# A change to a kernel

A Trainium2 kernel in Tile for eight cores. Each change is traced through the code before it is run; then its result is given, and at the end why.

## The inputs

From the reference program:

~~~python
D_MODEL = 1024
BATCH = 1
SEQ = 512
DEPTH = 1
D_PLE = 256
EPS = 1e-6
GLA_HEADS = 4
GLA_DK = 64
GLA_DV = 128
GLA_LOWRANK = 16
GLA_TAU = 16.0
GLA_CHUNK = 64
GLA_QK = GLA_HEADS * GLA_DK
GLA_V = GLA_HEADS * GLA_DV
CONV_WIDTH = D_MODEL // 2
CONV_K = 3
D_MIX = GLA_V + CONV_WIDTH
IN_SPLIT_SIZES = (GLA_QK, GLA_QK, GLA_V, GLA_V, GLA_LOWRANK, CONV_WIDTH, CONV_WIDTH, CONV_WIDTH)
D_IN = sum(IN_SPLIT_SIZES)
IN_SPLIT_POINTS = tuple(int(c) for c in np.cumsum(IN_SPLIT_SIZES)[:-1])
N_GROUPS = 4
EXPERTS_PER_GROUP = 4
N_EXPERTS = N_GROUPS * EXPERTS_PER_GROUP
TOP_K = 2
D_EXPERT = D_MODEL // 2
kernel_name = "hymba_gla_shortconv_hiermoe_ple"
_drawn_inputs = setup_float32
def setup_float32(seed: int = 0) -> dict:
    key = jax.random.key(0)
    ks = jax.random.split(key, 24)
    f32 = jnp.float32
    def nrm(k, shape, scale):
        return jax.random.normal(k, shape, f32) * scale
    def gain(k, shape):
        return 1.0 + 0.02 * jax.random.normal(k, shape, f32)
    L = DEPTH
    return {
        "x": nrm(ks[0], (BATCH, SEQ, D_MODEL), 1.0),
        "p": nrm(ks[1], (DEPTH, BATCH, SEQ, D_PLE), 1.0),
        "g_mix": gain(ks[2], (L, D_MODEL)),
        "w_in": nrm(ks[3], (L, D_MODEL, D_IN), D_MODEL ** -0.5),
        "w_gla_gate": nrm(ks[4], (L, GLA_LOWRANK, GLA_QK), GLA_LOWRANK ** -0.5),
        "b_gla_gate": nrm(ks[5], (L, GLA_QK), 0.1),
        "g_gla_out": gain(ks[6], (L, GLA_DV)),
        "w_conv": nrm(ks[7], (L, CONV_K, CONV_WIDTH), CONV_K ** -0.5),
        "w_out": nrm(ks[8], (L, D_MIX, D_MODEL), D_MIX ** -0.5),
        "g_moe": gain(ks[9], (L, D_MODEL)),
        "w_group": nrm(ks[10], (L, D_MODEL, N_GROUPS), D_MODEL ** -0.5),
        "b_group": nrm(ks[11], (L, N_GROUPS), 0.01),
        "w_router": nrm(ks[12], (L, D_MODEL, N_EXPERTS), D_MODEL ** -0.5),
        "b_router": nrm(ks[13], (L, N_EXPERTS), 0.01),
        "w_exp_gate": nrm(ks[14], (L, N_EXPERTS, D_MODEL, D_EXPERT), D_MODEL ** -0.5),
        "w_exp_up": nrm(ks[15], (L, N_EXPERTS, D_MODEL, D_EXPERT), D_MODEL ** -0.5),
        "w_exp_down": nrm(ks[16], (L, N_EXPERTS, D_EXPERT, D_MODEL), D_EXPERT ** -0.5),
        "g_ple": gain(ks[17], (L, D_MODEL)),
        "w_ple_gate": nrm(ks[18], (L, D_MODEL, D_MODEL), D_MODEL ** -0.5),
        "w_ple_proj": nrm(ks[19], (L, D_PLE, D_MODEL), D_PLE ** -0.5),
        "g_final": gain(ks[20], (D_MODEL,)),
    }
def setup_float32(seed=0):
    import zlib
    import numpy as np
    out = dict(_drawn_inputs(seed))
    spreads = {}
    factors = {'b_gla_gate': 2.73,
     'g_gla_out': 5.081,
     'g_moe': 3.58,
     'b_group': 4.377,
     'b_router': 8.0,
     'g_ple': 8.0,
     'g_final': 2.952}
    for name, (base, spread) in spreads.items():
        noise = np.random.default_rng([zlib.crc32(name.encode()), seed]).standard_normal(out[name].shape)
        drawn = base * np.exp(spread * noise) if base else spread * noise
        out[name] = __import__('jax').numpy.asarray(drawn.astype(out[name].dtype))
    for name, factor in factors.items():
        out[name] = (out[name] * factor).astype(out[name].dtype)
    return out
def setup_inputs():
    return {k: jnp.asarray(v).astype(jnp.bfloat16) for k, v in setup_float32(0).items()}
~~~

## The kernel

This version passes the check below. Parts that the changes do not touch are left out, as marked.

~~~python
import math
from concourse import bass, mybir
F32 = mybir.dt.float32
BF16 = mybir.dt.bfloat16
I32 = mybir.dt.int32
ALU = mybir.AluOpType
ACT = mybir.ActivationFunctionType
AX = mybir.AxisListType
GROUPS = [list(range(8))]
EPS = 1e-6
CAP = 128
def input_shard_spec():
    eight = ("core_a", "core_b", "hbm")
    return {
        "w_exp_gate": (None, eight, None, None),
        "w_exp_up": (None, eight, None, None),
        "w_exp_down": (None, eight, None, None),
    }
def kernel(tc, ins, outs):
    nc = tc.nc
    V, S, G, T, SP = nc.vector, nc.scalar, nc.gpsimd, nc.tensor, nc.sync
    out = outs[0][0]
    with tc.sbuf_pool(name="sb", bufs=1) as sb, tc.sbuf_pool(name="wk", bufs=2) as wk, \
            tc.psum_pool(name="pt", bufs=2) as pt, tc.psum_pool(name="pm", bufs=4) as pm, \
            tc.psum_pool(name="ps", bufs=1) as psm, tc.psum_pool(name="pw", bufs=1) as pw:
        shared = {"hall": "t8a", "allf": "t8a", "wcub": "t8b", "ob": "t8b", "hh": "t4a", "xg": "t4a",
                  "hl": "t4b", "yy": "t4b"}
        def tile(shape, dt, name):
            return sb.tile(shape, dt, name=name, tag=shared.get(name, name))
        def mmt(dt=F32, cols=512):
            return pm.tile([128, cols], dt, name="mm", tag="mm")
        def mst(dt=F32, cols=512):
            return psm.tile([128, cols], dt, name="ms", tag="ms")
        def after(ins_, before, why="order"):
            tc.add_manual_dep(ins_.ins, before.ins.name, NOSYNC, reason=why)
        def trt(dt=BF16, cols=1024):
            return pt.tile([128, cols], dt, name="tr", tag="tr")
        NOSYNC = mybir.DependencyInfo(mybir.DependencyClass.NoSync, mybir.DependencyReason.DATA)
# ... lines 39 to 44 left out
        scrap = pw.tile([128, 512], F32, name="scrap")
        def warm(n, after=None):
            for _ in range(n):
                w = T.matmul(scrap[:], lhsT=ones[:], rhs=hot[:], start=True, stop=True)
                if after is not None:
                    tc.add_manual_dep(w.ins, after.ins.name, NOSYNC, reason="in the wait behind this one")
            return w
        with tc.high_priority():
            spid = SP.partition_id()
            vpid = V.partition_id()
        S.preload_act_table_set("natural_log_exp_and_others")
        w0 = warm(4)
        x_dram = ins["x"][0]
        w_in = ins["w_in"][0].rearrange("(k p) f -> p k f", p=128)
        rows = tile([24, 128], BF16, "rows")
        rows2 = tile([5, 128], BF16, "rows2")
        S.dma_start(out=rows[0:8, :], in_=ins["g_mix"][0].rearrange("(k p) -> k p", p=128))
        S.dma_start(out=wa[:, :, 0:16], in_=w_in[:, :, 1536:1552])
        S.dma_start(out=rows[8:16, :], in_=ins["g_moe"][0].rearrange("(k p) -> k p", p=128))
        S.dma_start(out=rows[16:24, :], in_=ins["g_ple"][0].rearrange("(k p) -> k p", p=128))
        head_s = SP.snap(spid // 2, min_val=0, max_val=3)
        half_s = SP.snap(spid % 2, min_val=0, max_val=1)
        xt = tile([128, 2, 1024], BF16, "xt")
# ... lines 68 to 71 left out
        wcub = tile([128, 3, 8, 128], BF16, "wcub")
        wgate = tile([16, 64], BF16, "wgate")
# ... lines 74 to 87 left out
        xown = tile([128, 512], BF16, "xown")
# ... lines 89 to 91 left out
        gated = {}
        def load(event, dst, src):
            gated.setdefault(event, []).append(SP.dma_start(out=dst, in_=src))
        def fire(event, ins_):
            for d in gated.pop(event, ()):
                tc.add_manual_dep(d.ins, ins_.ins.name,
                                  mybir.DependencyInfo(mybir.DependencyClass.Sync, mybir.DependencyReason.DATA),
                                  reason="keep the DMA queues free for the exchange")
        wout = tile([128, 8, 1024], BF16, "wout")
        wo_src = ins["w_out"][0].rearrange("(k p) f -> p k f", p=128)
        gfin = tile([128, 512], BF16, "gfin")
# ... lines 103 to 106 left out
        wpg = tile([128, 8, 1024], BF16, "wpg")
# ... lines 108 to 138 left out
        idb = tile([128, 128], BF16, "idb")
        G.affine_select(out=idb[:], in_=ones[:], pattern=[[-1, 128]], compare_op=ALU.is_equal,
                        fill=0.0, base=0, channel_multiplier=1)
        idf = tile([128, 128], F32, "idf")
# ... lines 143 to 147 left out
        spread = tile([16, 4, 32], BF16, "spread")
        G.tensor_copy(spread[:], idb[0:16, 0:32].unsqueeze(1).broadcast_to([16, 4, 32]))
        causal = tile([128, 128], BF16, "causal")
        G.affine_select(out=causal[:], in_=ones[:], pattern=[[1, 128]], compare_op=ALU.is_ge,
                        fill=0.0, base=0, channel_multiplier=-1)
# ... lines 153 to 160 left out
        strict = tile([128, 128], BF16, "strict")
        G.affine_select(out=strict[:], in_=ones[:], pattern=[[1, 128]], compare_op=ALU.is_gt,
                        fill=0.0, base=0, channel_multiplier=-1)
        iota = tile([128, 128], F32, "iota")
        G.iota(iota[:], pattern=[[1, 128]], base=0, channel_multiplier=0,
               allow_small_or_imprecise_dtypes=True)
        eps_o = tile([128, 1], F32, "eps_o")
        G.memset(eps_o[:], 128 * EPS)
        eps_d = tile([128, 1], F32, "eps_d")
        G.memset(eps_d[:], 1024 * EPS)
        def rsqrt(dst, src, eps):
            V.tensor_scalar(dst, src, eps, None, ALU.add)
            G.tensor_tensor(dst, dst, mhalf[:, 0:dst.shape[1]], ALU.pow)
        def rsqrt_act(dst, src, eps):
            S.activation(dst, src, ACT.Ln, bias=eps[:])
            return S.activation(dst, dst, ACT.Exp, scale=-0.5)
        cps = mst(BF16, 1024)
        one = T.transpose(cps[:, 0:24], rows[:], idb[0:24, 0:24])
        after(one, w0)
        w0 = warm(5, one)
        cols = tile([128, 29], F32, "cols")
        V.tensor_copy(cols[:, 0:24], cps[:, 0:24])
        gmix, gmoe, gple = cols[:, 0:8], cols[:, 8:16], cols[:, 16:24]
        wcv, bz = cols[:, 24:27], cols[:, 27:28]
        gout = tile([128, 1], F32, "gout")
        rt = tile([128, 2], F32, "rt")
        sq0 = wk.tile([128, 1024], BF16, name="sq")
        S.activation(sq0[:], xt[:, 0], ACT.Square, accum_out=rt[:, 0:1])
        sq1 = wk.tile([128, 1024], BF16, name="sq")
        V.scalar_tensor_tensor(sq1[:], xt[:, 1], 1.0, xt[:, 1], ALU.mult, ALU.mult, accum_out=rt[:, 1:2])
        hh = tile([128, 8, 258], BF16, "hh")
        hl = tile([128, 8, 258], BF16, "hl")
        tpv = []
        for q in range(2):
            tpv.append(trt()[:].rearrange("p (k t) -> p k t", k=4))
            for k in range(4):
                for m in range(2):
                    one = T.transpose(tpv[q][:, k, m * 128:(m + 1) * 128],
                                xt[:, m, (q * 4 + k) * 128:(q * 4 + k + 1) * 128], idb[:])
                    if k == 0:
                        after(one, w0)
        order = [q * 4 + k for k in range(4) for q in range(2)]
        for kk in order:
            S.activation(hh[:, kk, 2:258], tpv[kk // 4][:, kk % 4], ACT.Copy, scale=gmix[:, kk:kk + 1])
            last_lo = V.scalar_tensor_tensor(hl[:, kk, 2:258], tpv[kk // 4][:, kk % 4], gmix[:, kk:kk + 1], hh[:, kk, 2:258],
                                   ALU.mult, ALU.subtract)
        hx = (hh, hl)
        tph = mst(BF16, 1024)
        T.transpose(tph[:, 0:16], xh[:], idb[0:16, 0:16])
        xhf = tile([128, 2, 8], F32, "xhf")
        one = V.tensor_copy(xhf[:], tph[:, 0:16].rearrange("p (t k) -> p t k", t=2))
        xhq = tile([128, 2, 8], F32, "xhq")
        G.tensor_tensor(xhq[:], xhf[:], xhf[:], ALU.mult)
        G.tensor_tensor(xhf[:], xhf[:], gmix.unsqueeze(1).broadcast_to([128, 2, 8]), ALU.mult)
        G.tensor_copy(hh[:, :, 0:2].rearrange("p k t -> p t k"), xhf[:])
        G.tensor_tensor(hl[:, :, 0:2].rearrange("p k t -> p t k"), xhf[:],
                        hh[:, :, 0:2].rearrange("p k t -> p t k"), ALU.subtract)
        after(V.tensor_scalar(rt[:], rt[:], 1024 * EPS, None, ALU.add), last_lo)
        G.tensor_tensor(rt[:], rt[:], mhalf[:], ALU.pow)
        V.tensor_scalar(rt[:], rt[:], 32.0, None, ALU.mult)
        dg = tile([128, 2, 128], F32, "dg")
        prb = mst()
        for m in range(2):
            V.tensor_scalar(dg[:, m], idf[:], rt[:, m:m + 1], None, ALU.mult)
            T.matmul(prb[:, m * 128:(m + 1) * 128], lhsT=onesq[:], rhs=dg[:, m], start=True, stop=True)
        rB = tile([128, 258], F32, "rB")
        S.copy(rB[:, 2:258], prb[:, 0:256])
        pa, pkq = mmt(), mmt()
        pc = [mmt(), mmt()]
        def step(t, i, kk, parts):
            first, last = t == 0 and i == 0, t == 1 and i == 7
            if "a" in parts:
                g = kk // 2
                T.matmul(pa[g * 32:(g + 1) * 32, 0:256], lhsT=wa[:, kk], rhs=hx[t][:, kk, 2:258],
                         start=(t == 0 and kk % 2 == 0), stop=(t == 1 and kk % 2 == 1), tile_position=(0, g * 32))
            if "k" in parts:
                T.matmul(pkq[:, 0:256], lhsT=wkq[:, kk], rhs=hx[t][:, kk, 2:258], start=first, stop=last)
            for n, part in enumerate("cu"):
                if part in parts:
                    T.matmul(pc[n][:, 0:258], lhsT=wcub[:, n, kk], rhs=hx[t][:, kk, 0:258], start=first, stop=last)
# ... lines 241 to 246 left out
        for i, kk in enumerate(order):
            step(0, i, kk, "u")
        for t in range(2):
            for i, kk in enumerate(order):
                step(t, i, kk, "a")
        for i, kk in enumerate(order):
            step(1, i, kk, "k")
        aT = tile([128, 256], F32, "aT")
        V.tensor_tensor(aT[:], pa[:, 0:256], rB[:, 2:258], ALU.mult)
        tpr = mst(BF16, 1024)
        T.transpose(tpr[:, 0:5], rows2[:], idb[0:5, 0:5])
        V.tensor_copy(cols[:, 24:29], tpr[:, 0:5])
        V.tensor_scalar(gout[:], cols[:, 28:29], math.sqrt(128.0), None, ALU.mult)
        prh = mst()
        T.matmul(prh[:, 0:16], lhsT=onesq[:], rhs=xhq[:].rearrange("p t k -> p (t k)"), start=True, stop=True)
        rh2 = tile([128, 2], F32, "rh2")
        V.tensor_reduce(out=rh2[:], in_=prh[:, 0:16].rearrange("p (t k) -> p t k", t=2), axis=AX.X, op=ALU.add)
        rsqrt(rh2[:], rh2[:], 1024 * EPS)
        V.tensor_scalar(rB[:, 0:2], rh2[:], 32.0, hm[:], ALU.mult, ALU.mult)
        pwg = mst()
        T.matmul(pwg[:, 0:128], lhsT=spread[:].rearrange("a c k -> a (c k)"),
                 rhs=wgate[:].unsqueeze(1).broadcast_to([16, 2, 64]), start=True, stop=True)
        wgf = tile([128, 128], F32, "wgf")
        V.tensor_copy(wgf[:], pwg[:, 0:128])
        for i, kk in enumerate(order):
            step(1, i, kk, "cu")
        pz = trt(F32, 512)
        T.matmul(pz[:, 0:256], lhsT=wgf[:], rhs=aT[:], start=True, stop=True)
        kq = tile([128, 4, 64], F32, "kq")
        V.tensor_tensor(kq[:].rearrange("p n t -> p (n t)"), pkq[:, 0:256], rB[:, 2:258], ALU.mult)
        pb = mmt()
        n = 0
        for t in range(2):
            for k in range(8):
                T.matmul(pb[:, 0:256], lhsT=wcub[:, 2, k], rhs=hx[t][:, k, 2:258], start=(n == 0), stop=(n == 15))
                n += 1
        pc.append(pb)
# ... lines 284 to 323 left out
        ryc = tile([128, 8, 2, 32], BF16, "ryc")
        ryg = tile([128, 8, 2, 32], BF16, "ryg")
        with tc.collective(replica_groups=GROUPS, shared_outs=[every[:], ryc[:], ryg[:]], sems=3) as cc:
# ... lines 327 to 341 left out
            inc = cc.remote_dma_broadcast_einops(
                ryc[:], yc[:].rearrange("p c (s i) -> p c s i", i=32), remote_sem=cc.sems[1],
                rearrange="R p c S i -> S p R c i")
            cc.wait_inc(cc.sems[1], inc, acquire=[ryc[:]])
            vg = tile([128, 2, 256], F32, "vg")
            v, gg = vg[:, :, 0:128], vg[:, :, 128:256]
# ... lines 348 to 388 left out
            cc.wait_inc(cc.sems[0], inc, acquire=[every[:]])
            po = [mmt() for m in range(2)]
            for m in range(2):
                one = T.matmul(po[m][:, 0:128], lhsT=sT[:, m], rhs=v[:, m], start=True, stop=False)
                after(one, pu_last)
            one = T.matmul(po[1][:, 0:128], lhsT=q2[:].rearrange("p n t -> p (n t)"), rhs=u0[:], start=False, stop=False)
            px = mmt()
            def outproj(g, ry, n):
                rya = ry[:].rearrange("p (a b) c i -> p a b c i", b=2)
                for c in range(2):
                    for a in range(4):
                        for h in range(2):
                            for b in range(2):
                                o = h * 64 + b * 32
                                last = T.matmul(px[o:o + 32, :], lhsT=rya[:, a, b, c, :], tile_position=(0, o),
                                                rhs=wout[:, g * 4 + a, h * 512:(h + 1) * 512],
                                                start=(n == 0), stop=(n == 15))
                        n += 1
                return last
            out1 = outproj(1, ryc, 0)
            tpp = mst(BF16, 1024)
            for k in range(2):
                T.transpose(tpp[:, k * 64:(k + 1) * 64], pown[:, k * 128:(k + 1) * 128], idb[0:64, 0:64])
            pT = tile([128, 2, 64], BF16, "pT")
            V.tensor_copy(pT[:], tpp[:, 0:128].rearrange("p (k n) -> p k n", k=2))
            gs = tile([128, 2, 128], F32, "gs")
            S.activation(gs[:], gg, ACT.Abs)
            S.activation(gs[:], gs[:], ACT.Exp, scale=-1.0)
            S.activation(gs[:], gs[:], ACT.Ln, bias=1.0)
            V.scalar_tensor_tensor(gs[:], gg, 0.0, gs[:], ALU.min, ALU.subtract)
# ... lines 419 to 426 left out
            for m in range(2):
                T.matmul(po[m][:, 0:128], lhsT=qs[:, 2 * m:2 * m + 2].rearrange("p n t -> p (n t)"), rhs=rs[:],
                         start=False, stop=True)
                S.activation(sqo[:, m], po[m][:, 0:128], ACT.Square, accum_out=ro[:, m:m + 1])
                V.tensor_tensor(yb[:, m], po[m][:, 0:128], gs[:, m], ALU.mult)
            rsqrt_act(ro[:], ro[:], eps_o)
            ty = trt(F32, 512)
            for m in range(2):
                V.tensor_scalar(yb[:, m], yb[:, m], ro[:, m:m + 1], None, ALU.mult)
                T.transpose(ty[:, m * 128:(m + 1) * 128], yb[:, m], idf[:])
            yg = tile([128, 2, 256], BF16, "yg")
            V.tensor_scalar(yg[:, 0], ty[:, 0:256], gout[:], None, ALU.mult)
            got = V.scalar_tensor_tensor(yg[:, 1], ty[:, 0:256], gout[:], yg[:, 0], ALU.mult, ALU.subtract)
            fire("y", got)
            inc = cc.remote_dma_broadcast_einops(
                ryg[:], yg[:].rearrange("p c (s i) -> p c s i", i=32), remote_sem=cc.sems[2],
                rearrange="R p c S i -> S p R c i")
            cc.wait_inc(cc.sems[2], inc, acquire=[ryg[:]])
        pair = tile([128, 128], F32, "pair")
        one = G.tensor_tensor(pair[:, 0:64], idf[:, 0:64], idf[:, 64:128], ALU.add)
        G.tensor_copy(pair[:, 64:128], pair[:, 0:64])
        fold = tile([128, 4, 64], BF16, "fold")
        G.memset(fold[:], 0.0)
        fold16 = tile([128, 16], F32, "fold16")
        one = V.tensor_reduce(out=fold16[:], in_=idf[:].rearrange("p (r i) -> p i r", i=16), axis=AX.X, op=ALU.add)
        after(one, got)
        for j in range(4):
            G.tensor_copy(fold[:, j, j * 16:(j + 1) * 16], fold16[:])
        outproj(0, ryg, 8)
        x1 = tile([128, 512], F32, "x1")
        V.tensor_tensor(x1[:], px[:], xown[:], ALU.add)
        def row_rstd(src, name, act=False):
            ssn = tile([128, 1], F32, name + "_s")
            sq = wk.tile([128, 1024], BF16, name="sq")
            S.activation(sq[:, 0:512], src, ACT.Square, accum_out=ssn[:])
            pr = trt(F32, 512)
            T.matmul(pr[:, 0:1], lhsT=pair[:], rhs=ssn[:], start=True, stop=True)
            r = tile([128, 1], F32, name + "_r")
            if act:
                rsqrt_act(r[:], pr[:, 0:1], eps_d)
            else:
                rsqrt(r[:], pr[:, 0:1], 1024 * EPS)
            return r
        wrf = tile([128, 8, 20], F32, "wrf")
        V.tensor_tensor(wrf[:], wrt[:], gmoe.unsqueeze(2).broadcast_to([128, 8, 20]), ALU.mult)
        V.tensor_scalar(wrf[:], wrf[:], 32.0, None, ALU.mult)
        px1 = trt(F32, 512)
        for c in range(4):
            T.transpose(px1[:, c * 128:(c + 1) * 128], x1[:, c * 128:(c + 1) * 128], idf[:])
        r1 = row_rstd(x1[:], "n1", act=True)
        hs = tile([128, 512], BF16, "hs")
        V.tensor_scalar(hs[:], x1[:], r1[:], 32.0, ALU.mult, ALU.mult)
        x1T = tile([128, 4, 128], F32, "x1T")
        S.copy(x1T[:], px1[:].rearrange("p (c n) -> p c n", c=4))
        hall = tile([128, 4, 1024], BF16, "hall")
        def route():
            plg = mmt()
            for h in range(2):
                for c in range(4):
                    last = T.matmul(plg[0:64, 0:20], lhsT=x1T[:, c, h * 64:(h + 1) * 64], rhs=wrf[:, h * 4 + c],
                             start=(h == 0 and c == 0), stop=(h == 1 and c == 3))
            warm(8, last)
            lg = tile([64, 20], F32, "lg")
            V.scalar_tensor_tensor(lg[:], plg[0:64, 0:20], r1[0:64, :], brt[:], ALU.mult, ALU.add)
            gm = tile([64, 1], F32, "gm")
            V.tensor_reduce(out=gm[:], in_=lg[:, 0:4], axis=AX.X, op=ALU.max)
            pen = tile([64, 4], F32, "pen")
            V.tensor_scalar(pen[:], lg[:, 0:4], gm[:], -1e30, ALU.is_lt, ALU.mult)
            ml = tile([64, 16], F32, "ml")
            V.tensor_tensor(ml[:].rearrange("p (g e) -> p g e", e=4), lg[:, 4:20].rearrange("p (g e) -> p g e", e=4),
                            pen[:].unsqueeze(2).broadcast_to([64, 4, 4]), ALU.add)
            top = tile([64, 8], F32, "top")
            V.max(top[:], ml[:])
            gd = tile([64, 20], F32, "gd")
            V.tensor_scalar(gd[:, 0:4], lg[:, 0:4], gm[:], None, ALU.subtract)
            V.tensor_scalar(gd[:, 4:20], ml[:], top[:, 0:1], None, ALU.subtract)
            ge = tile([64, 20], F32, "ge")
            last_exp = S.activation(ge[:], gd[:], ACT.Exp)
            gsum = tile([64, 2], F32, "gsum")
            V.tensor_reduce(out=gsum[:, 0:1], in_=ge[:, 0:4], axis=AX.X, op=ALU.add)
            comb = tile([64, 16], F32, "comb")
            V.scalar_tensor_tensor(comb[:], ml[:], top[:, 1:2], ge[:, 4:20], ALU.is_ge, ALU.mult, accum_out=gsum[:, 1:2])
            den = tile([64, 1], F32, "den")
            V.tensor_tensor(den[:], gsum[:, 0:1], gsum[:, 1:2], ALU.mult)
            V.reciprocal(den[:], den[:])
            fire("comb", V.tensor_scalar(comb[:], comb[:], den[:], None, ALU.mult))
            pre = S.preload_act_table_set("silu_and_others")
            tc.add_manual_dep(pre.ins, last_exp.ins.name,
                              mybir.DependencyInfo(mybir.DependencyClass.NoSync, mybir.DependencyReason.DATA),
                              reason="after the last exponential of the routing")
            return comb
        cmb = tile([128, 4, 2], F32, "cmb")
        with tc.collective(replica_groups=GROUPS, shared_outs=[hall[:], cmb[:]], sems=2) as cc:
# ... lines 520 to 529 left out
            cc.wait_inc(rc, incc, acquire=[cmb[:]])
            cc.wait_inc(rh, inc, acquire=[hall[:]])
        selz = tile([128, 14], BF16, "selz")
        G.memset(selz[:, 0:6], 0.0)
# ... lines 534 to 545 left out
        pos = tile([128, 8], F32, "pos")
        V.tensor_tensor(pos[:], ppos[:, 0:8], off[:], ALU.add)
        cnt = tile([1, 1], I32, "cnt")
        V.tensor_reduce(out=cnt[:], in_=pcnt[0:1, 0:2], axis=AX.X, op=ALU.max)
        ob = tile([128, 4, 1024], BF16, "ob")
        def experts(r):
            po_ = pos
            if r:
                po_ = tile([128, 8], F32, f"pos{r}")
                V.tensor_scalar(po_[:], pos[:], float(-CAP * r), None, ALU.add)
            P = tile([128, 4, 2, 128], BF16, "P")
            Pw = tile([128, 4, 2, 128], BF16, "Pw")
# ... lines 558 to 564 left out
            xg = tile([128, 8, 2, 128], BF16, "xg")
            for k in range(8):
                q = mmt()
                for j in range(4):
                    T.matmul(q[:, 0:256], lhsT=hall[:, j, k * 128:(k + 1) * 128],
                             rhs=P[:, j].rearrange("p e s -> p (e s)"), start=(j == 0), stop=(j == 3))
                d = xg[:, k].rearrange("p e s -> p (e s)")
                if k % 2 == 0:
                    S.activation(d, q[:, 0:256], ACT.Copy, scale=gmoe[:, k:k + 1])
                else:
                    V.tensor_scalar(d, q[:, 0:256], gmoe[:, k:k + 1], None, ALU.mult)
            PT = tile([128, 2, 4, 128], BF16, "PT")
            yy = tile([128, 2, 1024], BF16, "yy")
            hid = tile([128, 2, 4, 128], BF16, "hid")
            for e in range(2):
                for f in range(4):
                    fs = slice(f * 128, (f + 1) * 128)
                    qg = mmt()
                    qu = mmt()
                    for k in range(8):
                        T.matmul(qg[:, 0:128], lhsT=wg[:, e, k, fs], rhs=xg[:, k, e], start=(k == 0), stop=(k == 7))
                    for k in range(8):
                        T.matmul(qu[:, 0:128], lhsT=wu[:, e, k, fs], rhs=xg[:, k, e], start=(k == 0), stop=(k == 7))
                    sg = wk.tile([128, 128], F32, name="sg")
                    S.activation(sg[:], qg[:, 0:128], ACT.Silu)
                    V.tensor_tensor(hid[:, e, f], sg[:], qu[:, 0:128], ALU.mult)
            for e in range(2):
                tq = trt()
                for j in range(4):
                    T.transpose(tq[:, j * 128:(j + 1) * 128], Pw[:, j, e], idb[:])
                V.tensor_copy(PT[:, e], tq[:, 0:512].rearrange("p (j t) -> p j t", j=4))
            for e in range(2):
                for h in range(2):
                    q = mmt()
                    for f in range(4):
                        T.matmul(q[:], lhsT=hid[:, e, f], rhs=wd[:, e, f, h * 512:(h + 1) * 512],
                                 start=(f == 0), stop=(f == 3))
                    if h == 0:
                        S.copy(yy[:, e, 0:512], q[:])
                    else:
                        V.tensor_copy(yy[:, e, 512:1024], q[:])
            for j in range(4):
                for h in range(2):
                    q = mmt()
                    for e in range(2):
                        T.matmul(q[:], lhsT=PT[:, e, j], rhs=yy[:, e, h * 512:(h + 1) * 512],
                                 start=(e == 0), stop=(e == 1))
                    d = ob[:, j, h * 512:(h + 1) * 512]
                    if r:
                        V.tensor_tensor(d, q[:], d, ALU.add)
                    elif h == 0:
                        S.copy(d, q[:])
                    else:
                        V.tensor_copy(d, q[:])
        experts(0)
        for kk in range(8):
            V.tensor_scalar(wpg[:, kk], wpg[:, kk], gple[:, kk:kk + 1], None, ALU.mult)
        gf32 = tile([128, 512], F32, "gf32")
        G.tensor_scalar(gf32[:], gfin[:], 32.0, None, ALU.mult)
        nmax = nc.values_load(cnt[0:1, 0:1], min_val=0, max_val=512)
        with tc.If(nmax > CAP):
            for r in range(1, 4):
                experts(r)
        rj = [tile([128, 1024], BF16, f"rj{j}") for j in range(4)]
        with tc.collective(replica_groups=GROUPS, shared_outs=[t[:] for t in rj], sems=4) as cc:
            incs = []
            for j in range(4):
                incs.append(cc.remote_dma_broadcast_einops(
                    rj[j][:], ob[:, j], remote_sem=cc.sems[j], rearrange="R (S i) f -> S (R i) f", sizes={"i": 16}))
            for j in range(4):
                cc.wait_inc(cc.sems[j], incs[j], acquire=[rj[j][:]])
        ppp = mmt()
        for k in range(2):
            for h in range(2):
                T.matmul(ppp[h * 64:(h + 1) * 64, :], lhsT=pT[:, k], rhs=wpp[:, k, h * 512:(h + 1) * 512],
                         start=(k == 0), stop=(k == 1))
        pph = tile([128, 512], F32, "pph")
        S.activation(pph[:], ppp[:], ACT.Copy, scale=0.5)
        C2 = [slice(0, 256), slice(256, 512)]
        px2 = [mmt(), mmt()]
        for c in range(2):
            for h in range(2):
                T.matmul(px2[c][h * 64:(h + 1) * 64, 0:256], lhsT=idf[:, h * 64:(h + 1) * 64], rhs=x1[:, C2[c]],
                         start=True, stop=False)
        for j in range(4):
            for c in range(2):
# ... lines 651 to 666 left out
        for c in range(2):
            sq = wk.tile([128, 1024], BF16, name="sq")
# ... lines 669 to 676 left out
        x3 = tile([128, 512], F32, "x3")
        ss3 = tile([128, 2], F32, "ss3")
        x3g = tile([128, 512], F32, "x3g")
        for c in range(2):
            pgt = mmt()
            for kk in range(8):
                for h in range(2):
                    T.matmul(pgt[h * 64:(h + 1) * 64, 0:256], lhsT=x2T[:, kk % 4, (kk // 4) * 64:(kk // 4) * 64 + 64],
                             rhs=wpg[:, kk, h * 512 + c * 256:h * 512 + (c + 1) * 256], start=(kk == 0), stop=(kk == 7))
            last_tanh = S.activation(th[:, C2[c]], pgt[:, 0:256], ACT.Tanh, scale=r2s[:])
            V.scalar_tensor_tensor(th[:, C2[c]], th[:, C2[c]], 1.0, pph[:, C2[c]], ALU.add, ALU.mult)
            V.tensor_tensor(x3[:, C2[c]], th[:, C2[c]], px2[c][:, 0:256], ALU.add)
            sq = wk.tile([128, 1024], BF16, name="sq")
            V.scalar_tensor_tensor(sq[:, 0:256], x3[:, C2[c]], 1.0, x3[:, C2[c]], ALU.mult, ALU.mult,
                                   accum_out=ss3[:, c:c + 1])
            (G if c == 0 else V).tensor_tensor(x3g[:, C2[c]], x3[:, C2[c]], gf32[:, C2[c]], ALU.mult)
        pre = S.preload_act_table_set("natural_log_exp_and_others")
        tc.add_manual_dep(pre.ins, last_tanh.ins.name, NOSYNC, reason="after the last tanh")
        pr3 = trt(F32, 512)
        for c in range(2):
            T.matmul(pr3[:, 0:1], lhsT=pair[:], rhs=ss3[:, c:c + 1], start=(c == 0), stop=(c == 1))
        r3 = tile([128, 1], F32, "r3")
        rsqrt_act(r3[:], pr3[:, 0:1], eps_d)
        fin = tile([128, 512], BF16, "fin")
        S.activation(fin[:, C2[0]], x3g[:, C2[0]], ACT.Copy, scale=r3[:])
        V.tensor_scalar(fin[:, C2[1]], x3g[:, C2[1]], r3[:], None, ALU.mult)
        allf = tile([128, 8, 512], BF16, "allf")
        with tc.collective(replica_groups=GROUPS, shared_outs=[allf[:]], sems=1) as cc:
            (recv,) = cc.sems
            inc = cc.remote_dma_broadcast_einops(allf[:], fin[:], remote_sem=recv, repeat="R p f -> S p R f")
            cc.wait_inc(recv, inc, acquire=[allf[:]])
        for h in range(2):
            for b in range(2):
# ... lines 710 to 713 left out
~~~

## The check

Each version is built for the chip and then run in the instruction-level simulator with its race detector on. The run must end, and the outputs must be finite and agree with the reference within bounds. A version can fail by a data race, a semaphore race, a deadlock, NaN or inf, wrong values, a read of memory that it has not written, or a refusal by the build. The simulator fills memory that was never written with NaN and refuses most reads of bytes that still belong to an earlier tile. Tile gives a tile its slot at its first write; tiles of one tag take their slots in the order in which the code first writes them, while other ready work may be reordered; a deadlock over slots is found when the kernel is built. The race detector takes semaphore waits and drains, with what follows from them, as order. Queue order serves between TensorE's matmuls and transposes, except in the row-tile case below; on another engine it does not order a compute instruction's write after an earlier compute instruction's read, whatever the distance. It also counts as data races, when nothing orders them, two engines on one PSUM bank and 32-partition quadrant, reads included; two matmuls from different row tiles of one tiling mode into one bank and quadrant; and two Pool instructions in which different Q7 cores both read or both write the same 16 partitions, the cores being counted from each operand's start partition. A wait on an engine's compute instruction covers its earlier compute instructions. Most reads of SBUF or PSUM bytes last written under another tensor's name are refused, padding included.

## Change 1, to the kernel above

~~~diff
--- before.py
+++ after.py
@@ -23,7 +23,7 @@
     with tc.sbuf_pool(name="sb", bufs=1) as sb, tc.sbuf_pool(name="wk", bufs=2) as wk, \
             tc.psum_pool(name="pt", bufs=2) as pt, tc.psum_pool(name="pm", bufs=4) as pm, \
             tc.psum_pool(name="ps", bufs=1) as psm, tc.psum_pool(name="pw", bufs=1) as pw:
-        shared = {"hall": "t8a", "allf": "t8a", "wcub": "t8b", "ob": "t8b", "hh": "t4a", "xg": "t4a",
+        shared = {"hall": "t8a", "allf": "t8a", "wcub": "t8b", "ob": "t8b", "ovf": "wout", "hh": "t4a", "xg": "t4a",
                   "hl": "t4b", "yy": "t4b"}
         def tile(shape, dt, name):
             return sb.tile(shape, dt, name=name, tag=shared.get(name, name))
@@ -53,7 +53,7 @@
             spid = SP.partition_id()
             vpid = V.partition_id()
         S.preload_act_table_set("natural_log_exp_and_others")
-        w0 = warm(4)
+        w0 = warm(6)
         x_dram = ins["x"][0]
         w_in = ins["w_in"][0].rearrange("(k p) f -> p k f", p=128)
         rows = tile([24, 128], BF16, "rows")
@@ -161,23 +161,23 @@
         strict = tile([128, 128], BF16, "strict")
         G.affine_select(out=strict[:], in_=ones[:], pattern=[[1, 128]], compare_op=ALU.is_gt,
                         fill=0.0, base=0, channel_multiplier=-1)
-        iota = tile([128, 128], F32, "iota")
+        iota = tile([128, 128], BF16, "iota")
         G.iota(iota[:], pattern=[[1, 128]], base=0, channel_multiplier=0,
                allow_small_or_imprecise_dtypes=True)
         eps_o = tile([128, 1], F32, "eps_o")
         G.memset(eps_o[:], 128 * EPS)
         eps_d = tile([128, 1], F32, "eps_d")
-        G.memset(eps_d[:], 1024 * EPS)
+        G.memset(eps_d[:], EPS)
         def rsqrt(dst, src, eps):
             V.tensor_scalar(dst, src, eps, None, ALU.add)
             G.tensor_tensor(dst, dst, mhalf[:, 0:dst.shape[1]], ALU.pow)
-        def rsqrt_act(dst, src, eps):
-            S.activation(dst, src, ACT.Ln, bias=eps[:])
+        def rsqrt_act(dst, src, eps, scale=1.0):
+            S.activation(dst, src, ACT.Ln, bias=eps[:], scale=scale)
             return S.activation(dst, dst, ACT.Exp, scale=-0.5)
         cps = mst(BF16, 1024)
         one = T.transpose(cps[:, 0:24], rows[:], idb[0:24, 0:24])
         after(one, w0)
-        w0 = warm(5, one)
+        w0 = warm(2, one)
         cols = tile([128, 29], F32, "cols")
         V.tensor_copy(cols[:, 0:24], cps[:, 0:24])
         gmix, gmoe, gple = cols[:, 0:8], cols[:, 8:16], cols[:, 16:24]
@@ -190,20 +190,20 @@
         V.scalar_tensor_tensor(sq1[:], xt[:, 1], 1.0, xt[:, 1], ALU.mult, ALU.mult, accum_out=rt[:, 1:2])
         hh = tile([128, 8, 258], BF16, "hh")
         hl = tile([128, 8, 258], BF16, "hl")
-        tpv = []
-        for q in range(2):
-            tpv.append(trt()[:].rearrange("p (k t) -> p k t", k=4))
-            for k in range(4):
-                for m in range(2):
-                    one = T.transpose(tpv[q][:, k, m * 128:(m + 1) * 128],
-                                xt[:, m, (q * 4 + k) * 128:(q * 4 + k + 1) * 128], idb[:])
-                    if k == 0:
-                        after(one, w0)
+        tpv = [trt()[:].rearrange("p (k t) -> p k t", k=4) for q in range(2)]
         order = [q * 4 + k for k in range(4) for q in range(2)]
+        for m in range(2):
+            for kk in order:
+                one = T.transpose(tpv[kk // 4][:, kk % 4, m * 128:(m + 1) * 128],
+                                  xt[:, m, kk * 128:(kk + 1) * 128], idb[:])
+                if m == 0 and kk < 2:
+                    after(one, w0)
         for kk in order:
             S.activation(hh[:, kk, 2:258], tpv[kk // 4][:, kk % 4], ACT.Copy, scale=gmix[:, kk:kk + 1])
-            last_lo = V.scalar_tensor_tensor(hl[:, kk, 2:258], tpv[kk // 4][:, kk % 4], gmix[:, kk:kk + 1], hh[:, kk, 2:258],
+            lo = V.scalar_tensor_tensor(hl[:, kk, 2:258], tpv[kk // 4][:, kk % 4], gmix[:, kk:kk + 1], hh[:, kk, 2:258],
                                    ALU.mult, ALU.subtract)
+            if kk == order[2]:
+                mid_lo = lo
         hx = (hh, hl)
         tph = mst(BF16, 1024)
         T.transpose(tph[:, 0:16], xh[:], idb[0:16, 0:16])
@@ -215,7 +215,7 @@
         G.tensor_copy(hh[:, :, 0:2].rearrange("p k t -> p t k"), xhf[:])
         G.tensor_tensor(hl[:, :, 0:2].rearrange("p k t -> p t k"), xhf[:],
                         hh[:, :, 0:2].rearrange("p k t -> p t k"), ALU.subtract)
-        after(V.tensor_scalar(rt[:], rt[:], 1024 * EPS, None, ALU.add), last_lo)
+        after(V.tensor_scalar(rt[:], rt[:], 1024 * EPS, None, ALU.add), mid_lo)
         G.tensor_tensor(rt[:], rt[:], mhalf[:], ALU.pow)
         V.tensor_scalar(rt[:], rt[:], 32.0, None, ALU.mult)
         dg = tile([128, 2, 128], F32, "dg")
@@ -225,6 +225,15 @@
             T.matmul(prb[:, m * 128:(m + 1) * 128], lhsT=onesq[:], rhs=dg[:, m], start=True, stop=True)
         rB = tile([128, 258], F32, "rB")
         S.copy(rB[:, 2:258], prb[:, 0:256])
+        pwg = mst()
+        T.matmul(pwg[:, 0:128], lhsT=spread[:].rearrange("a c k -> a (c k)"),
+                 rhs=wgate[:].unsqueeze(1).broadcast_to([16, 2, 64]), start=True, stop=True)
+        wgf = tile([128, 128], F32, "wgf")
+        V.tensor_copy(wgf[:], pwg[:, 0:128])
+        tpr = mst(BF16, 1024)
+        T.transpose(tpr[:, 0:5], rows2[:], idb[0:5, 0:5])
+        V.tensor_copy(cols[:, 24:29], tpr[:, 0:5])
+        V.tensor_scalar(gout[:], cols[:, 28:29], math.sqrt(128.0), None, ALU.mult)
         pa, pkq = mmt(), mmt()
         pc = [mmt(), mmt()]
         def step(t, i, kk, parts):
@@ -253,25 +262,16 @@
             step(1, i, kk, "k")
         aT = tile([128, 256], F32, "aT")
         V.tensor_tensor(aT[:], pa[:, 0:256], rB[:, 2:258], ALU.mult)
-        tpr = mst(BF16, 1024)
-        T.transpose(tpr[:, 0:5], rows2[:], idb[0:5, 0:5])
-        V.tensor_copy(cols[:, 24:29], tpr[:, 0:5])
-        V.tensor_scalar(gout[:], cols[:, 28:29], math.sqrt(128.0), None, ALU.mult)
+        pz = trt(F32, 512)
+        T.matmul(pz[:, 0:256], lhsT=wgf[:], rhs=aT[:], start=True, stop=True)
+        for i, kk in enumerate(order):
+            step(1, i, kk, "cu")
         prh = mst()
         T.matmul(prh[:, 0:16], lhsT=onesq[:], rhs=xhq[:].rearrange("p t k -> p (t k)"), start=True, stop=True)
         rh2 = tile([128, 2], F32, "rh2")
         V.tensor_reduce(out=rh2[:], in_=prh[:, 0:16].rearrange("p (t k) -> p t k", t=2), axis=AX.X, op=ALU.add)
         rsqrt(rh2[:], rh2[:], 1024 * EPS)
         V.tensor_scalar(rB[:, 0:2], rh2[:], 32.0, hm[:], ALU.mult, ALU.mult)
-        pwg = mst()
-        T.matmul(pwg[:, 0:128], lhsT=spread[:].rearrange("a c k -> a (c k)"),
-                 rhs=wgate[:].unsqueeze(1).broadcast_to([16, 2, 64]), start=True, stop=True)
-        wgf = tile([128, 128], F32, "wgf")
-        V.tensor_copy(wgf[:], pwg[:, 0:128])
-        for i, kk in enumerate(order):
-            step(1, i, kk, "cu")
-        pz = trt(F32, 512)
-        T.matmul(pz[:, 0:256], lhsT=wgf[:], rhs=aT[:], start=True, stop=True)
         kq = tile([128, 4, 64], F32, "kq")
         V.tensor_tensor(kq[:].rearrange("p n t -> p (n t)"), pkq[:, 0:256], rB[:, 2:258], ALU.mult)
         pb = mmt()
@@ -392,20 +392,20 @@
                 one = T.matmul(po[m][:, 0:128], lhsT=sT[:, m], rhs=v[:, m], start=True, stop=False)
                 after(one, pu_last)
             one = T.matmul(po[1][:, 0:128], lhsT=q2[:].rearrange("p n t -> p (n t)"), rhs=u0[:], start=False, stop=False)
-            px = mmt()
-            def outproj(g, ry, n):
+            px = [mmt() for c in range(2)]
+            C2 = [slice(0, 256), slice(256, 512)]
+            def outproj(ry, steps):
                 rya = ry[:].rearrange("p (a b) c i -> p a b c i", b=2)
-                for c in range(2):
-                    for a in range(4):
-                        for h in range(2):
-                            for b in range(2):
-                                o = h * 64 + b * 32
-                                last = T.matmul(px[o:o + 32, :], lhsT=rya[:, a, b, c, :], tile_position=(0, o),
-                                                rhs=wout[:, g * 4 + a, h * 512:(h + 1) * 512],
-                                                start=(n == 0), stop=(n == 15))
-                        n += 1
-                return last
-            out1 = outproj(1, ryc, 0)
+                for n in steps:
+                    g, l, a = (1, 0)[n // 8], n // 4 % 2, n % 4
+                    for h in range(2):
+                        for b in range(2):
+                            o = h * 64 + b * 32
+                            for c in range(2):
+                                T.matmul(px[c][o:o + 32, 0:256], lhsT=rya[:, a, b, l, :], tile_position=(0, o),
+                                         rhs=wout[:, g * 4 + a, h * 512 + c * 256:h * 512 + (c + 1) * 256],
+                                         start=(n == 0), stop=(n == 15))
+            outproj(ryc, range(0, 5))
             tpp = mst(BF16, 1024)
             for k in range(2):
                 T.transpose(tpp[:, k * 64:(k + 1) * 64], pown[:, k * 128:(k + 1) * 128], idb[0:64, 0:64])
@@ -429,6 +429,7 @@
                          start=False, stop=True)
                 S.activation(sqo[:, m], po[m][:, 0:128], ACT.Square, accum_out=ro[:, m:m + 1])
                 V.tensor_tensor(yb[:, m], po[m][:, 0:128], gs[:, m], ALU.mult)
+            outproj(ryc, range(5, 8))
             rsqrt_act(ro[:], ro[:], eps_o)
             ty = trt(F32, 512)
             for m in range(2):
@@ -452,32 +453,28 @@
         after(one, got)
         for j in range(4):
             G.tensor_copy(fold[:, j, j * 16:(j + 1) * 16], fold16[:])
-        outproj(0, ryg, 8)
+        outproj(ryg, range(8, 16))
         x1 = tile([128, 512], F32, "x1")
-        V.tensor_tensor(x1[:], px[:], xown[:], ALU.add)
-        def row_rstd(src, name, act=False):
-            ssn = tile([128, 1], F32, name + "_s")
-            sq = wk.tile([128, 1024], BF16, name="sq")
-            S.activation(sq[:, 0:512], src, ACT.Square, accum_out=ssn[:])
-            pr = trt(F32, 512)
-            T.matmul(pr[:, 0:1], lhsT=pair[:], rhs=ssn[:], start=True, stop=True)
-            r = tile([128, 1], F32, name + "_r")
-            if act:
-                rsqrt_act(r[:], pr[:, 0:1], eps_d)
-            else:
-                rsqrt(r[:], pr[:, 0:1], 1024 * EPS)
-            return r
         wrf = tile([128, 8, 20], F32, "wrf")
         V.tensor_tensor(wrf[:], wrt[:], gmoe.unsqueeze(2).broadcast_to([128, 8, 20]), ALU.mult)
-        V.tensor_scalar(wrf[:], wrf[:], 32.0, None, ALU.mult)
-        px1 = trt(F32, 512)
-        for c in range(4):
-            T.transpose(px1[:, c * 128:(c + 1) * 128], x1[:, c * 128:(c + 1) * 128], idf[:])
-        r1 = row_rstd(x1[:], "n1", act=True)
+        x1T = tile([128, 4, 128], F32, "x1T")
+        ss1 = tile([128, 2], F32, "ss1")
+        for c in range(2):
+            V.tensor_tensor(x1[:, C2[c]], px[c][:, 0:256], xown[:, C2[c]], ALU.add)
+            sq = wk.tile([128, 1024], BF16, name="sq")
+            S.activation(sq[:, 0:256], x1[:, C2[c]], ACT.Square, accum_out=ss1[:, c:c + 1])
+            px1 = trt(F32, 512)
+            for i in range(2):
+                T.transpose(px1[:, i * 128:(i + 1) * 128], x1[:, c * 256 + i * 128:c * 256 + (i + 1) * 128], idf[:])
+            V.tensor_copy(x1T[:, 2 * c:2 * c + 2], px1[:, 0:256].rearrange("p (c n) -> p c n", c=2))
+        pr1 = mst()
+        for c in range(2):
+            T.matmul(pr1[:, 0:1], lhsT=pair[:], rhs=ss1[:, c:c + 1], start=(c == 0), stop=(c == 1))
+        r1 = tile([128, 1], F32, "r1")
+        rsqrt_act(r1[:], pr1[:, 0:1], eps_d, 1.0 / 1024)
         hs = tile([128, 512], BF16, "hs")
-        V.tensor_scalar(hs[:], x1[:], r1[:], 32.0, ALU.mult, ALU.mult)
-        x1T = tile([128, 4, 128], F32, "x1T")
-        S.copy(x1T[:], px1[:].rearrange("p (c n) -> p c n", c=4))
+        S.activation(hs[:, C2[0]], x1[:, C2[0]], ACT.Copy, scale=r1[:])
+        V.tensor_scalar(hs[:, C2[1]], x1[:, C2[1]], r1[:], None, ALU.mult)
         hall = tile([128, 4, 1024], BF16, "hall")
         def route():
             plg = mmt()
@@ -548,7 +545,7 @@
         cnt = tile([1, 1], I32, "cnt")
         V.tensor_reduce(out=cnt[:], in_=pcnt[0:1, 0:2], axis=AX.X, op=ALU.max)
         ob = tile([128, 4, 1024], BF16, "ob")
-        def experts(r):
+        def experts(r, PT, yy):
             po_ = pos
             if r:
                 po_ = tile([128, 8], F32, f"pos{r}")
@@ -573,8 +570,6 @@
                     S.activation(d, q[:, 0:256], ACT.Copy, scale=gmoe[:, k:k + 1])
                 else:
                     V.tensor_scalar(d, q[:, 0:256], gmoe[:, k:k + 1], None, ALU.mult)
-            PT = tile([128, 2, 4, 128], BF16, "PT")
-            yy = tile([128, 2, 1024], BF16, "yy")
             hid = tile([128, 2, 4, 128], BF16, "hid")
             for e in range(2):
                 for f in range(4):
@@ -592,7 +587,7 @@
                 tq = trt()
                 for j in range(4):
                     T.transpose(tq[:, j * 128:(j + 1) * 128], Pw[:, j, e], idb[:])
-                V.tensor_copy(PT[:, e], tq[:, 0:512].rearrange("p (j t) -> p j t", j=4))
+                V.tensor_copy(PT[e], tq[:, 0:512])
             for e in range(2):
                 for h in range(2):
                     q = mmt()
@@ -600,39 +595,53 @@
                         T.matmul(q[:], lhsT=hid[:, e, f], rhs=wd[:, e, f, h * 512:(h + 1) * 512],
                                  start=(f == 0), stop=(f == 3))
                     if h == 0:
-                        S.copy(yy[:, e, 0:512], q[:])
+                        S.copy(yy[e][:, 0:512], q[:])
                     else:
-                        V.tensor_copy(yy[:, e, 512:1024], q[:])
-            for j in range(4):
-                for h in range(2):
-                    q = mmt()
-                    for e in range(2):
-                        T.matmul(q[:], lhsT=PT[:, e, j], rhs=yy[:, e, h * 512:(h + 1) * 512],
-                                 start=(e == 0), stop=(e == 1))
-                    d = ob[:, j, h * 512:(h + 1) * 512]
-                    if r:
-                        V.tensor_tensor(d, q[:], d, ALU.add)
-                    elif h == 0:
-                        S.copy(d, q[:])
-                    else:
-                        V.tensor_copy(d, q[:])
-        experts(0)
-        for kk in range(8):
-            V.tensor_scalar(wpg[:, kk], wpg[:, kk], gple[:, kk:kk + 1], None, ALU.mult)
-        gf32 = tile([128, 512], F32, "gf32")
-        G.tensor_scalar(gf32[:], gfin[:], 32.0, None, ALU.mult)
+                        last = V.tensor_copy(yy[e][:, 512:1024], q[:])
+            return last
+        def scatter(j, PT, yy, on_pool):
+            for h in range(2):
+                q = mmt()
+                for e in range(2):
+                    T.matmul(q[:], lhsT=PT[e][:, j * 128:(j + 1) * 128], rhs=yy[e][:, h * 512:(h + 1) * 512],
+                             start=(e == 0), stop=(e == 1))
+                d = ob[:, j, h * 512:(h + 1) * 512]
+                if h == 0 and on_pool:
+                    part = wk.tile([128, 512], BF16, name="part")
+                    S.copy(part[:], q[:])
+                    G.tensor_tensor(d, part[:], d, ALU.add)
+                else:
+                    last = V.tensor_tensor(d, q[:], d, ALU.add)
+            return last
+        def fold_gain(kk, behind, on_act=False):
+            if on_act:
+                one = S.activation(wpg[:, kk], wpg[:, kk], ACT.Copy, scale=gple[:, kk:kk + 1])
+            else:
+                one = V.tensor_scalar(wpg[:, kk], wpg[:, kk], gple[:, kk:kk + 1], None, ALU.mult)
+                after(one, behind)
+        yy0 = tile([128, 2, 1024], BF16, "yy")
+        PT0 = tile([128, 2, 512], BF16, "PT")
+        G.memset(ob[:], 0.0)
+        last = experts(0, [PT0[:, e] for e in range(2)], [yy0[:, e] for e in range(2)])
         nmax = nc.values_load(cnt[0:1, 0:1], min_val=0, max_val=512)
         with tc.If(nmax > CAP):
+            ovf = tile([128, 8, 1024], BF16, "ovf")
             for r in range(1, 4):
-                experts(r)
+                PTr, yyr = [ovf[:, 2 + e, 0:512] for e in range(2)], [ovf[:, e] for e in range(2)]
+                experts(r, PTr, yyr)
+                for j in range(4):
+                    scatter(j, PTr, yyr, False)
         rj = [tile([128, 1024], BF16, f"rj{j}") for j in range(4)]
         with tc.collective(replica_groups=GROUPS, shared_outs=[t[:] for t in rj], sems=4) as cc:
             incs = []
             for j in range(4):
+                last = scatter(j, [PT0[:, e] for e in range(2)], [yy0[:, e] for e in range(2)], j < 3)
                 incs.append(cc.remote_dma_broadcast_einops(
                     rj[j][:], ob[:, j], remote_sem=cc.sems[j], rearrange="R (S i) f -> S (R i) f", sizes={"i": 16}))
             for j in range(4):
                 cc.wait_inc(cc.sems[j], incs[j], acquire=[rj[j][:]])
+        for kk in range(8):
+            fold_gain(kk, last, kk > 5)
         ppp = mmt()
         for k in range(2):
             for h in range(2):
@@ -640,7 +649,6 @@
                          start=(k == 0), stop=(k == 1))
         pph = tile([128, 512], F32, "pph")
         S.activation(pph[:], ppp[:], ACT.Copy, scale=0.5)
-        C2 = [slice(0, 256), slice(256, 512)]
         px2 = [mmt(), mmt()]
         for c in range(2):
             for h in range(2):
@@ -689,14 +697,14 @@
             sq = wk.tile([128, 1024], BF16, name="sq")
             V.scalar_tensor_tensor(sq[:, 0:256], x3[:, C2[c]], 1.0, x3[:, C2[c]], ALU.mult, ALU.mult,
                                    accum_out=ss3[:, c:c + 1])
-            (G if c == 0 else V).tensor_tensor(x3g[:, C2[c]], x3[:, C2[c]], gf32[:, C2[c]], ALU.mult)
+            (G if c == 0 else V).tensor_tensor(x3g[:, C2[c]], x3[:, C2[c]], gfin[:, C2[c]], ALU.mult)
         pre = S.preload_act_table_set("natural_log_exp_and_others")
         tc.add_manual_dep(pre.ins, last_tanh.ins.name, NOSYNC, reason="after the last tanh")
         pr3 = trt(F32, 512)
         for c in range(2):
             T.matmul(pr3[:, 0:1], lhsT=pair[:], rhs=ss3[:, c:c + 1], start=(c == 0), stop=(c == 1))
         r3 = tile([128, 1], F32, "r3")
-        rsqrt_act(r3[:], pr3[:, 0:1], eps_d)
+        rsqrt_act(r3[:], pr3[:, 0:1], eps_d, 1.0 / 1024)
         fin = tile([128, 512], BF16, "fin")
         S.activation(fin[:, C2[0]], x3g[:, C2[0]], ACT.Copy, scale=r3[:])
         V.tensor_scalar(fin[:, C2[1]], x3g[:, C2[1]], r3[:], None, ALU.mult)
~~~

### Trace

1. The diff, hunk by hunk.
 - `shared` gains `"ovf": "wout"`. `warm(4)` becomes 6 and `warm(5, one)` becomes 2.
 - `iota` becomes BF16. `eps_d` becomes `EPS`, and `rsqrt_act` takes a `scale`.
 - The x transposes run m outermost over `order`; `mid_lo` replaces `last_lo`.
 - `pwg` and `tpr` (tag `ms`, one bank) move ahead of the projections. `pz` (tag `tr`) moves ahead of the "cu" steps, and `prh` behind them.
 - `px` becomes two `mm` tiles; `outproj` is split into steps 0-4, 5-7 and 8-15.
 - `row_rstd` is removed. `ss1`, `pr1` and `r1` replace it, by halves; the factors 32 go.
 - `experts` takes `PT` and `yy`. `scatter` adds into an `ob` that is set to zero, partly on Pool through `part`; it runs inside the last collective.
 - `fold_gain` moves behind that collective; `gf32` goes.

2. Transposes. `order` is 0,4,1,5,2,6,3,7. First trip: kk=0 writes `tpv[0]`, kk=4 writes `tpv[1]`; tag `tr` has two slots, in that first-write order. Last trip: m=1, kk=7 writes `tpv[1][:, 3, 128:256]`. All 16 blocks of 128 columns are written before the ScalarE and VectorE reads of a whole `tpv[..][:, kk % 4]`. Is any block missed? No: 2 × 8 = 16, each 128 elements wide, so the paired half-word writes of a BF16 transpose stay aligned. `mid_lo` is set at kk=1, once; the edge is on VectorE from an earlier instruction, so it cannot close a cycle.

3. Tag `ms`, one slot. The printed order is now `cps`, `tph`, `prb`, `pwg`, `tpr`, `prh`. `pwg` waits for `S.copy(rB[:, 2:258], ...)`, which needs `dg` and `onesq`, nothing from the projections. `tpr` waits for the copy to `wgf`, and `prh` for the copy to `cols[:, 24:29]`. Each reader depends only on instructions in front of it. Could `rows2` or `wgate` be held by an event that fires later? Their loads are left out; `gated` is defined after the `wgate` line, and the only printed early event, "y", already sat behind `gout`. Nothing printed makes a cycle.

4. `pz` takes the third `tr` tile. It needs the reads of `tpv[0]` to be over, which the `hh` and `hl` writes in front of the matmuls give. `wgf` and `aT` are both written above it. `rB[:, 0:2]` is written later than before, but no printed line between the old and the new place reads those two columns.

5. Tag `mm`, four slots. `po[0]`, `po[1]`, `px[0]`, `px[1]` are first written in that order, so all four are live together. Is a fifth first written before `po` is read? In the printed lines of that collective nothing else takes `mmt()`: `tpp` is `ms`, `ty` is `tr`. Lines 348-388 and 419-426 are left out, so an earlier tile living on there cannot be checked. The next printed one, `plg`, comes after `po` has been read by the Square and the multiply, and `px` by the adds into `x1`.

6. `outproj` arithmetic. n=0: g=1, l=0, a=0. n=5: g=1, l=1, a=1, in the second piece. n=8: g=0, l=0, a=0 with `ryg`. n=15: g=0, l=1, a=3, stop. For each n the four `o` values 0, 32, 64, 96 times two `c` give eight outputs in two banks. Does a start flag wipe another group's bits? Clearing covers the bank times the quadrants written, as the Trainium skill's PSUM page says; each (bank, quadrant) gets `start` once, at n=0. K is 128 in every one, so there are no different row tiles. `rhs` columns `h * 512 + c * 256` match `x1[:, C2[c]]`.

7. Halved `x1`. `px1` is drawn twice from `tr`, two slots; chunk c*2+i lands in `x1T[:, 2c+i]`, so all four chunks are written. `pr1` sums two matmuls over `ss1[:, 0:1]` and `ss1[:, 1:2]` in its own bank, start at c=0. `px[0]` is read while `px[1]` may still be written: the banks differ.

8. Scaling. Before: 32 / sqrt(sum + 1024·EPS). Now 1 / sqrt(sum/1024 + EPS), the same number. `wrf` loses 32, `hs` loses 32, `gfin` replaces 32·`gfin` with `r3` scaled likewise. Another user of `eps_d` may lie in lines 669-676; with an unscaled sum near or above 1024, an eps of 1e-6 in place of 1e-3 does not show. Does BF16 `iota` lose integers? 0 to 127 fit in eight significant bits; its readers (558-564) are left out, and a compare of bf16 with an fp32 scalar is read at fp32.

9. `ob`. `G.memset(ob[:], 0.0)` writes all 8 KiB under the name `ob`, after the `wcub` matmuls free tag `t8b`. j=0, h=0: ScalarE copies PSUM into `part`, Pool adds SBUF to SBUF, so Pool never touches PSUM. h=1: VectorE reads one PSUM input and one SBUF input, which is legal. j=3: both halves on VectorE, and `last` is set. Without overflow the sum is 0 + q rounded to bf16 once, as before. All Pool operands of this step start at partition 0, so each core keeps its 16 partitions. `part` has two slots and three uses; Tile makes the third copy wait for the first Pool add.

10. Overflow branch. `ovf` is [128, 8, 1024] BF16, 16 KiB, the size of `wout`; the last `wout` reader is `outproj(ryg, range(8, 16))`, far above. Rows 0-1 hold `yy`, 2-3 hold `PT`; only written parts are read. `yy0` and `PT0` stay live over the If, and since the branch no longer draws tags `yy` or `PT`, their single slots cannot be demanded twice. That would have been a deadlock; `PTr, yyr = ...` closes it.

11. Last collective. Each `ob[:, j]` broadcast is traced after its `scatter`, so the DMA depends on both writers; the waits come after all four sends, with the same semaphores and increments. `fold_gain` writes `wpg` before the `pgt` matmuls; kk 6 and 7 use ScalarE Copy with a pointer scale, a form used for `hh`. The `after` edge is VectorE to VectorE.

12. Removed names and space. `out1`, `row_rstd`, `gf32` and `last_lo` have no printed reader left. `C2` is now defined earlier in the same function. `part` adds 2 KiB; `gf32` frees 2 KiB and `iota` 256 bytes, so the total does not grow materially.

13. Weighing. No printed line gives a certain fault. The riskiest new access is the four-deep use of `mm` with `px` split, closed in the printed code by `po` being read before `plg` draws a slot. Next is `yy0` living over the If, closed by `ovf`. What stays open is only in omitted lines. The forecast is that the version passes.

Verdict before the run: it passes the check (chance of passing: 79 in 100).

### Result

The version passed the check.

## Why change 1 passed

A near version deadlocked:

~~~text
concourse.bass_interp.DeadlockException: Deadlock detected!
Tile tr_612 (needed by I-614, InstMatmult from kernel.py::437) is waiting for a slot of tag 'tr' (without tag= or offset=, a tile's tag is its name) of pool 'pt' (bufs=2); all of that tag's slots are held by tr_521, tr_522.
If the tiles on a line above must be live at the same time, raise bufs= for their tag or give some of them another tag.
Core 0, ins I-183, InstDMACopy from kernel.py::94 deadlocked waiting for instruction I-619, InstTensorScalarPtr from kernel.py::440 to complete in instruction I-183
[cut]
~~~

From that version to this one:

~~~diff
--- before.py
+++ after.py
@@ -393,5 +393,5 @@
                 after(one, pu_last)
             one = T.matmul(po[1][:, 0:128], lhsT=q2[:].rearrange("p n t -> p (n t)"), rhs=u0[:], start=False, stop=False)
-            px = [trt(F32, 512) for c in range(2)]
+            px = [mmt() for c in range(2)]
             C2 = [slice(0, 256), slice(256, 512)]
             def outproj(ry, steps):
@@ -464,5 +464,5 @@
             sq = wk.tile([128, 1024], BF16, name="sq")
             S.activation(sq[:, 0:256], x1[:, C2[c]], ACT.Square, accum_out=ss1[:, c:c + 1])
-            px1 = mmt()
+            px1 = trt(F32, 512)
             for i in range(2):
                 T.transpose(px1[:, i * 128:(i + 1) * 128], x1[:, c * 256 + i * 128:c * 256 + (i + 1) * 128], idf[:])
~~~

The tightest place is slot life: both halves of `px` stay live from `outproj(ryc, range(0, 5))` through `outproj(ryg, range(8, 16))` to the add `V.tensor_tensor(x1[:, C2[c]], px[c][:, 0:256], ...)`. Between them the code first writes `ty = trt(F32, 512)`, a tile of tag `tr`, whose pool `pt` has two bufs.

The passing version keeps this right with `px = [mmt() for c in range(2)]`: `po` and `px` fill the four `mm` slots, and no printed line draws another `mm` tile before `po` is read.

The near version had `px = [trt(F32, 512) for c in range(2)]`. Its message says `tr_612` waits for a slot of tag `tr` held by `tr_521, tr_522`; counted from the hunk headers, line 437 is the transpose into `ty`, so `tr_612` is `ty`, and the two holders are the `px` tiles, which the differing line puts in `tr` and which are still open there. The cycle: `ty` needs a `px` slot, `px` needs `ryg`, `ryg` needs `yg`, and `yg` reads `ty`. The message's DMA from line 94 is a `load`, and I-619 from line 440 is `got`, so it is a load held by `fire("y", got)`, behind the same `ty`. The rule, one slot per live tile of a tag, comes from the message and the pool's `bufs`.

The swap of `px1` to `trt` only moves a short-lived tile.

On a chip. No chip run of this version is shown, and a pass in the simulator leaves that open.

The trace in hindsight. The forecast was right. Step 5 decided it: it counted four live `mm` tiles and noted "`ty` is `tr`", though it did not say that `px` in `tr` would starve `ty`. Step 7 placed `px1` in `tr` correctly.

Step 12 says "`part` adds 2 KiB"; [128, 512] BF16 is 1 KiB per partition and pool `wk` has two bufs, so 2 KiB in all holds, and `gf32` frees 2 KiB, `iota` 256 bytes. That recount therefore leaves step 12 standing. Two labels are false: steps 1 and 11 call the `rj` exchange the last collective, though the one for `allf` comes after it, and step 10 speaks of a tag `yy`, though `shared` gives `yy` the tag `t4b`. What those steps conclude does not rest on either label.

Step 5's doubt on lines 348-388 and 419-426, step 3's on `rows2` and `wgate`, and step 8's on the `iota` readers rested on left-out code; the pass settles them for the simulator. The overflow branch of step 10 may not have run: not run as far as the result shows.

To carry over. When an accumulator is split into tiles that stay open across an exchange, count the slots of its tag against every tile of that tag first written before the accumulator's last read, above all those that feed the exchange it waits for.
